# A change to a kernel

A Trainium2 kernel in raw Bass. Each change is traced through the code before it is run; then its result is given, and at the end why.

## The inputs

From the reference program:

~~~python
D_MODEL = 1024
BATCH = 1
SEQ = 512
DEPTH = 2
DEC_BATCH = 8
DEC_SEQ = 8
PAST_LEN = 4096
PAGE_SIZE = 128
N_MIXERS = 2
N_HGRN_LAYERS = (DEPTH + 1) // 2
N_S5_LAYERS = DEPTH // 2
HGRN_HEAD_DIM = 128
HGRN_HEADS = D_MODEL // HGRN_HEAD_DIM
HGRN_CHUNK = 32
S5_GROUP_CH = 16
S5_GROUPS = D_MODEL // S5_GROUP_CH
S5_STATE = 64
S5_DT_MIN = 1e-3
S5_DT_MAX = 1e-1
D_FF = 2816
MACARON_SCALE = 0.5
EPS = 1e-6
GATE_FLOOR = 1e-30
kernel_name = "hgrn2_s5_macaron_hybrid_step"
_drawn_inputs = setup_inputs
def setup_inputs(seed: int = 0) -> dict:
    key = jax.random.key(seed)
    ks = iter(jax.random.split(key, 32))
    f32 = jnp.float32
    def nrm(shape, scale):
        return jax.random.normal(next(ks), shape, f32) * scale
    def gain(shape):
        return 1.0 + nrm(shape, 0.02)
    D, F = D_MODEL, D_FF
    G, GC, P = S5_GROUPS, S5_GROUP_CH, S5_STATE
    H, K = HGRN_HEADS, HGRN_HEAD_DIM
    NA, NB = N_HGRN_LAYERS, N_S5_LAYERS
    return {
        "x_prompt": nrm((BATCH, SEQ, D), 1.0),
        "x_sample": nrm((DEC_BATCH, DEC_SEQ, D), 1.0),
        "state_hgrn": nrm((NA, DEC_BATCH, H, K, K), 0.3),
        "state_s5_re": nrm((NB, DEC_BATCH, G, P), 0.1),
        "state_s5_im": nrm((NB, DEC_BATCH, G, P), 0.1),
        "ln_ffn1": gain((DEPTH, D)),
        "ffn1_w_in": nrm((DEPTH, D, 2 * F), D ** -0.5),
        "ffn1_w_out": nrm((DEPTH, F, D), F ** -0.5),
        "ln_mix": gain((DEPTH, D)),
        "ln_ffn2": gain((DEPTH, D)),
        "ffn2_w_in": nrm((DEPTH, D, 2 * F), D ** -0.5),
        "ffn2_w_out": nrm((DEPTH, F, D), F ** -0.5),
        "hgrn_lb_logits": nrm((DEPTH, D), 0.1),
        "hgrn_w_in": nrm((NA, D, 4 * D), D ** -0.5),
        "hgrn_gnorm": gain((NA, K)),
        "hgrn_w_out": nrm((NA, D, D), D ** -0.5),
        "s5_a_re": -0.5 + nrm((NB, G, P), 0.01),
        "s5_a_im": jnp.pi * jnp.arange(P, dtype=f32) + nrm((NB, G, P), 0.01),
        "s5_log_dt": jax.random.uniform(next(ks), (NB, G), f32, math.log(S5_DT_MIN), math.log(S5_DT_MAX)),
        "s5_b_re": nrm((NB, G, P, GC), (2 * GC) ** -0.5),
        "s5_b_im": nrm((NB, G, P, GC), (2 * GC) ** -0.5),
        "s5_c_re": nrm((NB, G, GC, P), (2 * P) ** -0.5),
        "s5_c_im": nrm((NB, G, GC, P), (2 * P) ** -0.5),
        "s5_d": nrm((NB, D), 1.0),
        "s5_w_glu": nrm((NB, D, 2 * D), D ** -0.5),
        "ln_final": gain((D,)),
    }
def setup_inputs(seed=0):
    import zlib
    import numpy as np
    out = dict(_drawn_inputs(seed))
    spreads = {}
    factors = {'ln_ffn1': 3.681,
     'ln_ffn2': 5.747,
     'hgrn_gnorm': 15.982,
     's5_a_re': 16.727,
     's5_c_re': 24.504,
     's5_c_im': 24.648,
     'ln_final': 7.822}
    for name, (base, spread) in spreads.items():
        noise = np.random.default_rng([zlib.crc32(name.encode()), seed]).standard_normal(out[name].shape)
        drawn = base * np.exp(spread * noise) if base else spread * noise
        out[name] = __import__('jax').numpy.asarray(drawn.astype(out[name].dtype))
    for name, factor in factors.items():
        out[name] = (out[name] * factor).astype(out[name].dtype)
    return out
~~~

## The kernel

This version passes the check below. Parts that the changes do not touch are left out, as marked.

~~~python
from contextlib import ExitStack
import concourse.bass as bass
from concourse import mybir
F32 = mybir.dt.float32
F32R = mybir.dt.float32r
I32 = mybir.dt.int32
U8 = mybir.dt.uint8
ALU = mybir.AluOpType
ACT = mybir.ActivationFunctionType
D_MODEL = 1024
SEQ = 512
DEC_BATCH = 8
DEC_SEQ = 8
D_FF = 2816
HEADS = 8
# ... lines 16 to 22 left out
T = SEQ + SAMPLE
# ... lines 24 to 26 left out
NK = D_MODEL // P
# ... lines 28 to 42 left out
class Phase:
    def __init__(self, kind, name, pairs, kt, cols, at):
        self.kind, self.name, self.pairs, self.kt, self.cols = kind, name, pairs, kt, cols
# ... lines 46 to 49 left out
    def last_use(self, j):
        end = self.tile0 + self.pairs * self.cols
        return (int(self.kind != "glu"), end - 1 + j) if self.cols == 2 else (j, end)
def phases():
    at = {"pair": 0, "tile": 0}
# ... lines 55 to 60 left out
    out.append(Phase("hgrn_in", ("hgrn", 0), HEADS, NK, 2, at))
    out.append(Phase("hgrn_out", ("hgrn", 0), NK // 2, NK, 1, at))
# ... lines 63 to 81 left out
def build_trunk(nc, x_prompt, x_sample, state_hgrn, state_s5_re, state_s5_im, ln_ffn1, ffn1_w_in, ffn1_w_out,
# ... lines 83 to 85 left out
    PH, END = phases()
# ... lines 87 to 100 left out
    h_hi = sb("h_hi", [P, NK, T], F32R)
    h_lo = sb("h_lo", [P, NK, T], F32R)
# ... lines 103 to 150 left out
    o_hi = sb("o_hi", [P, NK, T], F32R)
    o_lo = sb("o_lo", [P, NK, T], F32R)
# ... lines 153 to 157 left out
    v_pad = sb("v_t", [P, T_PAD])
    v_t = v_pad[:, 0:T]
    pre = sb("pre", [P, T])
# ... lines 161 to 194 left out
    def stacked(ct):
        half, c = divmod(ct, NK // 2)
        at = half * ST // 2 + (c % 2) * G_CT
# ... lines 198 to 213 left out
    with ctx:
# ... lines 215 to 268 left out
        vt_full = sem("vt_full")
# ... lines 270 to 286 left out
        o_ready = sem("o_ready")
# ... lines 288 to 322 left out
        up_at, at = {}, 0
        for p in PH:
            if p.kind == "up":
# ... lines 326 to 331 left out
        MAKES = {("down", ("ffn1_0", 1)): 1, ("hgrn_out", ("hgrn", 0)): 2, ("down", ("ffn2_0", 1)): 3,
# ... lines 333 to 350 left out
        def _(sp):
# ... lines 352 to 360 left out
            def w_source(ph, j, i):
                kind, (name, g) = ph.kind, ph.name
                if kind in ("up", "down"):
# ... lines 364 to 366 left out
                if kind == "up":
                    v = w_in[layer].rearrange("(k p) (a f c) -> p k a f c", p=P, a=2, c=P)
                    return [v[:, :, a, i * 2 + (f0 + j), :] for a in range(2)]
                if kind == "down":
                    v = w_out[layer, f0 * P:(f0 + ph.kt) * P].rearrange("(k p) (m c) -> p k m c", p=P, c=P)
                    return [v[:, :, i * 2 + j, :]]
                if kind == "hgrn_in":
                    v = hgrn_w_in[0].rearrange("(k p) (r h c) -> p k r h c", p=P, r=4, c=P)
                    return [v[:, :, 2 * j + a, i, :] for a in range(2)]
                if kind == "hgrn_out":
# ... lines 377 to 379 left out
            def load_pair(ph, i):
                for j in range(2):
# ... lines 382 to 388 left out
                    else:
                        for r in range(2):
                            k0, k1 = r * ph.kt // 2, (r + 1) * ph.kt // 2
                            sp.dma_start(dst[:, 0, k0:k1], src[0][:, k0:k1]).then_inc(w_dma[j], 16)
# ... lines 393 to 430 left out
            for ph in PH:
                makes_s5 = ph.kind == "down" and ph.name[0] == "ffn1_0"
                if ph.kind == "hgrn_in":
# ... lines 434 to 439 left out
                    with sp.Fori(1, HEADS // 2) as i:
# ... lines 441 to 446 left out
                elif makes_s5:
# ... lines 448 to 451 left out
                elif ph.kind == "glu":
# ... lines 453 to 475 left out
                    with sp.Fori(1, ph.pairs) as i:
                        load_pair(ph, i)
                elif ph.kind == "up" and ph.name[0] == "ffn2_0":
                    with sp.Fori(0, NK // 2) as i:
                        load_pair(ph, i)
                        spread_taps(i + ph.name[1] * (NK // 2))
                    with sp.Fori(NK // 2, ph.pairs) as i:
                        load_pair(ph, i)
                else:
                    if ph is PH[0]:
                        load_pair(ph, 0)
                    with sp.Fori(int(ph is PH[0]), ph.pairs) as i:
                        load_pair(ph, i)
                    if ph.kind == "hgrn_out":
                        for h in (HEADS - 2, HEADS - 1):
# ... lines 491 to 502 left out
            for b in range(2):
                sp.wait_ge(s_st[b], 32 * HEADS // 2 + 1)
# ... lines 505 to 524 left out
        def _(act):
# ... lines 526 to 532 left out
            def split(ph, j, i, prev, i_prev):
                if prev is not None:
                    if i_prev is None:
                        s, n = prev.last_use(j)
                        act.wait_ge(full[s], n)
                    elif prev.kind == "glu":
                        for s in range(2):
                            act.wait_ge(full[s], i_prev * 2 + (prev.tile0 + j + 1))
                    elif prev.cols == 2:
                        act.wait_ge(full[1], i_prev * 2 + (prev.tile0 + j + 1))
                    else:
                        act.wait_ge(full[j], i_prev + (prev.tile0 + 1))
                act.wait_ge(w_dma[j], i * 32 + (ph.pair0 * 32 + 32))
                nc.scalar.activation(w_hi[j][:, 0:ph.size], w_raw[j][:, 0:ph.size], ACT.Copy).then_inc(w_hi_done[j], 1)
            def split_next(n, ph, j, i, last):
                if j == 0:
                    if isinstance(i, int) and i == 0:
                        if n and ph.kind != "hgrn_out":
                            split(ph, 1, 0, PH[n - 1], None)
                    else:
                        split(ph, 1, i, ph, i - 1)
                elif not last:
                    split(ph, 0, i + 1, ph, i)
                elif n + 1 < len(PH) and (ph.kind, ph.name) not in MAKES:
                    split(PH[n + 1], 0, 0, ph, None)
            def split_ahead(n, ph, j, last):
                if last and j == 0 and n + 1 < len(PH) and (ph.kind, ph.name) in MAKES:
                    split(PH[n + 1], 0, 0, ph, None)
            def norm_tile(r, m, taken):
# ... lines 562 to 568 left out
                elif fill is not None:
                    nc.scalar.activation(cols(h_hi, m), cols(x, m), ACT.Copy, scale=vec[:, bass.ds(m + gain, 1)])\
# ... lines 571 to 579 left out
            for m in range(NK):
                if m == 2:
                    split(PH[0], 0, 0, None, None)
                if m == 5:
                    split(PH[0], 1, 0, None, None)
                norm_tile(0, m, (x_read, m + 1))
            def ffn_up(n, ph):
                base = up_at[ph.name]
                def unit(i, j, last=False):
                    u = i * 2 + (base + j)
                    t = i * 2 + (ph.tile0 + j)
                    split_next(n, ph, j, i, last)
                    if ph.name[1] == 0 and j == 0 and isinstance(i, int) and i == 0:
                        root(READS[(ph.kind, ph.name)])
                    act.wait_ge(free[0], t + 1)
                    act.wait_ge(g_full, u)
                    nc.scalar.activation(t_s[:], t_a[:], ACT.Silu).then_inc(silu_done, 1)
                    act.wait_ge(g_full, u + 1)
                    act.wait_ge(begun, 1)
                    nc.scalar.activation(cols(g_hi, i * 2 + j), t_g[:], ACT.Copy).then_inc(g_hi_done, 1)
                for j in range(2):
                    unit(0, j)
                with act.Fori(1, ph.pairs - 1) as i:
                    for j in range(2):
                        unit(i, j)
                for j in range(2):
                    unit(ph.pairs - 1, j, last=True)
            def ffn_down(n, ph):
# ... lines 608 to 614 stand in the diff
                            act.wait_ge(ct_full, ct + 1)
                            act.wait_ge(cpart_done, ct)
                            v = ps[:, 7, 0:2 * P].rearrange("p (q g c) -> p q g c", g=2, c=GROUP_CH)
                            o = c_t[:].rearrange("p r s c -> p (r s) c")
                            nc.scalar.activation(o[0:STATE], v[0:STATE, :, 0], ACT.Copy)
                            nc.scalar.activation(o[STATE:P], v[STATE:P, :, 1], ACT.Copy).then_inc(ct_done, 1)
                            act.wait_ge(bl_full, ct + 1)
                            act.wait_ge(wb_st_done, ct * 16)
                            for q in range(2):
                                ins = nc.scalar.activation(wb_st[:, q].rearrange("p s q -> p (s q)"), ps[:, 4 + q, :],
                                                           ACT.Copy)
                            ins.then_inc(wbst_done, 1)
                            act.wait_ge(wbst_done, ct + 1)
                            act.wait_ge(begun, 1)
                            act.dma_start(wb_d[ct], wb_st[:]).then_inc(wb_st_done, 16)
                        else:
                            act.wait_ge(cpart_done, ct + 1)
                            act.wait_ge(begun, 1)
                            act.dma_start(wc_d[ct].rearrange("p r s q -> p (r s) q"),
                                          c_pow[:, :, :, GROUP_CH:].rearrange("p r s q -> p (r s) q"))\
                               .then_inc(wc_st_done, 16)
                    split_ahead(n, ph, j, last)
                    if r is not None:
# ... lines 638 to 650 left out
                with act.Fori(1, ph.pairs - 1) as i:
                    for j in range(2):
                        unit(i, j)
                for j in range(2):
                    unit(ph.pairs - 1, j, last=True)
            def hgrn(n_ph, ph):
                def project_f(n, b):
                    act.wait_ge(free[1], n * 2 + (ph.tile0 + 1))
                    nc.scalar.activation(k_t[b][:], pre[:], ACT.Sigmoid, scale=-1.0).then_inc(sig_done, 1)
                    if not isinstance(n, int) or n:
                        act.wait_ge(qk_done, n * LEVELS - (LEVELS - 2))
                    nc.scalar.activation(f_t[:], pre[:], ACT.Sigmoid).then_inc(sig_done, 1)
                def project_g(n, b):
                    act.wait_ge(free[1], n * 2 + (ph.tile0 + 2))
                    nc.scalar.activation(s_g[b][:], pre[:], ACT.Silu).then_inc(silu_g, 1)
                def take_turned(m, bank_done, dst, done):
                    act.wait_ge(bank_done, m + 1)
                    if not isinstance(m, int) or m:
# ... lines 669 to 671 left out
                def own_values(m):
                    act.wait_ge(vtok_done, m + 1)
                    if not isinstance(m, int) or m:
# ... lines 675 to 685 left out
                        ins = nc.scalar.activation(s_out[b][:, s, :], s_in[b][:, s, :], ACT.Copy, scale=e_t[:, at:at + 1])
                    ins.then_inc(decay_done, 1)
                def squares(m):
                    act.wait_ge(o_full, m + 1)
                    if not isinstance(m, int) or m:
                        act.wait_ge(og_done, m)
                    nc.scalar.activation(sq[:, 0:SEQ], ps[:, 5, :], ACT.Square)
                    nc.scalar.activation(sq[:, SEQ:T], ps[:, 4, 0:SAMPLE], ACT.Square).then_inc(osq_done, 1)
                def head_root(head):
                    act.wait_ge(r_full, head + 1)
                    nc.scalar.activation(halves(sq[:]), ps[:, 6:8, 0:HALF], ACT.Sqrt, scale=1.0 / P, bias=eps_t[:])\
                        .then_inc(osd_done, 1)
                def o_high(head):
                    if head is not None:
                        act.wait_ge(og_done, head + 1)
                        act.wait_ge(begun, 1)
                        nc.scalar.activation(cols(o_hi, head), ssq[:], ACT.Copy).then_inc(o_hi_done, 1)
                def step(n, b, m, turn, before, last=False):
                    if n is not None:
                        if isinstance(n, int) and n == 0:
                            split(ph, 1, 0, PH[n_ph - 1], None)
                            root(READS[(ph.kind, ph.name)])
                        else:
# ... lines 709 to 716 stand in the diff
                        act.wait_ge(wb_st_done, 16 * NK)
# ... lines 718 to 723 stand in the diff
                        else:
                            split(ph, 0, n + 1, ph, n)
                    if m is not None:
                        own_values(m)
# ... lines 728 to 734 stand in the diff
                step(0, 0, None, None, None)
                step(1, 1, 0, 0, None)
                with act.Fori(0, HEADS // 2 - 2) as i:
                    step(i * 2 + 2, 0, i * 2 + 1, i, i * 2)
                    step(i * 2 + 3, 1, i * 2 + 2, i + 1, i * 2 + 1)
                step(HEADS - 2, 0, HEADS - 3, HEADS // 2 - 2, HEADS - 4)
                step(HEADS - 1, 1, HEADS - 2, HEADS // 2 - 1, HEADS - 3, last=True)
                step(None, 0, HEADS - 1, HEADS // 2 - 1, HEADS - 2)
                step(None, 0, None, None, HEADS - 1)
            def s5(n, ph):
                root(4)
                act.wait_ge(sin_full, 1)
                for q in range(2):
                    v = ps[:, 6, 2 * P * q:2 * P * (q + 1)].rearrange("p (b s) -> p b s", s=ST)
                    ins = nc.scalar.activation(s5_s[:, q, :, PROMPT_BLOCKS:].rearrange("p s b -> p b s"), v, ACT.Copy)
                ins.then_inc(sin_done, 1)
                def take_v(ct):
                    act.wait_ge(v_full, ct + 1)
                    b = 4 + 2 * (ct % 2)
                    o = s5_v[:, :, ST_CT * ct:ST_CT * (ct + 1), :].rearrange("p r s n -> p r (s n)")
                    nc.scalar.activation(o, ps[:, b:b + 2, 0:HALF], ACT.Copy).then_inc(v_read, 1)
                for at in range(NK + 2):
                    if at < NK:
# ... lines 758 to 821 left out
                def unit(i, j, last=False):
                    split_next(n, ph, j, i, last)
# ... lines 824 to 827 left out
                    split_ahead(n, ph, j, last)
# ... lines 829 to 831 left out
                with act.Fori(1, ph.pairs - 1) as i:
                    for j in range(2):
                        unit(i, j)
                for j in range(2):
                    unit(ph.pairs - 1, j, last=True)
            for n, ph in enumerate(PH):
                {"up": ffn_up, "down": ffn_down, "hgrn_in": hgrn, "hgrn_out": ffn_down, "glu": s5}[ph.kind](n, ph)
# ... lines 839 to 849 left out
        def _(dve):
            link = Chain(dve, dve_link)
            V = nc.vector
            def norm_tile(r, m):
                gain, fill = NORMS[r]
                if fill is not None:
                    dve.wait_ge(h_hi_done, m + (fill * NK + 1))
                    V.scalar_tensor_tensor(out=cols(h_lo, m), in0=cols(x, m), scalar=vec[:, bass.ds(m + gain, 1)],
                                           in1=f32(cols(h_hi, m)), op0=ALU.mult, op1=ALU.subtract).then_inc(h_ready, 1)
# ... lines 859 to 861 left out
            def rest(ph, j, i):
                dve.wait_ge(w_hi_done[j], i + (ph.pair0 + 1))
                n = ph.size
                V.tensor_tensor(w_lo[j][:, 0:n], w_raw[j][:, 0:n], f32(w_hi[j][:, 0:n]), ALU.subtract)\
                    .then_inc(w_ready[j], 1)
            def rest_next(n, ph, j, i, last):
                if j == 0:
                    if not (isinstance(i, int) and i == 0) or ph.kind != "hgrn_out" and n:
                        rest(ph, 1, i)
                elif not last:
                    rest(ph, 0, i + 1)
                elif n + 1 < len(PH):
                    rest(PH[n + 1], 0, 0)
# ... lines 875 to 886 left out
            for m in range(NK + 1):
# ... lines 888 to 894 left out
                if m == 3:
                    rest(PH[0], 0, 0)
                if m == 6:
                    rest(PH[0], 1, 0)
# ... lines 899 to 1066 left out
            def ffn_up(n, ph):
                base = up_at[ph.name]
                if (ph.kind, ph.name) in READS:
                    reciprocal(READS[(ph.kind, ph.name)])
                def unit(i, j, last=False):
                    u = i * 2 + (base + j)
                    t = i * 2 + (ph.tile0 + j)
                    rest_next(n, ph, j, i, last)
# ... lines 1075 to 1086 left out
                if ph is PH[0]:
# ... lines 1088 to 1090 left out
                    unit(1, 0)
                    bounds()
                    unit(1, 1)
                    step_sizes()
                    unit(2, 0)
                    lambda_bar()
                    unit(2, 1)
                    b_factor()
                    unit(3, 0)
                    powers()
                    unit(3, 1)
                    first = 4
                with dve.Fori(first, ph.pairs - 1) as i:
                    for j in range(2):
                        unit(i, j)
                for j in range(2):
                    unit(ph.pairs - 1, j, last=True)
            def down(n, ph):
                r = MAKES.get((ph.kind, ph.name))
                pieces = ph.kind == "down" and ph.name[0] == "ffn1_0"
                if r is not None:
                    if ph.kind == "hgrn_out":
                        dve.wait_ge(o_ready, HEADS)
# ... lines 1114 to 1120 stand in the diff
                    m = i * 2 + j
                    dve.wait_ge(full[j], i + (ph.tile0 + 1))
                    V.scalar_tensor_tensor(out=halves(cols(x, m)), in0=pair(j), scalar=scale, in1=halves(cols(x, m)),
                                           op0=ALU.mult, op1=ALU.add).then_inc(free[j], 1)
                    if r is not None:
                        norm_tile(r, m)
                link.settle()
                at, per = link.base, 6 + 2 + 5 + 5 if pieces else 0
                if pieces:
                    for j in range(2):
                        unit(0, j)
                    assert link.n == per
                    link.n = 0
                if not pieces:
                    for j in range(2):
                        unit(0, j)
                with dve.Fori(1, ph.pairs - 1) as i:
                    link.base = i * per + at
                    for j in range(2):
                        unit(i, j)
                    assert link.n == per
                    link.n = 0
                link.base = (ph.pairs - 1) * per + at
                for j in range(2):
                    unit(ph.pairs - 1, j, last=True)
# ... lines 1146 to 1148 left out
            def hgrn(n_ph, ph):
# ... lines 1150 to 1153 left out
                def level(m, b, n):
                    dve.wait_ge(sc_full, m * LEVELS + (n + 1))
                    q, k = q_t[b], k_t[b]
                    if n == 0:
                        V.tensor_tensor(q[:], q[:], f_t[:], ALU.mult).then_inc(qk_done, 1)
                    else:
                        if n == 3 and (not isinstance(m, int) or m):
                            dve.wait_ge(decay_done, m)
                        half = HALVINGS[n - 1]
                        span = T if half < DEC_SEQ else SEQ
                        blocks = span // (2 * half)
                        at = {1: None, 2: 0, 4: 288, 8: 432, 16: 504, 32: 536, 64: 552, 128: 560}
                        e = f_t[:, 0:span] if half == 1 else e_t[:, at[half]:at[half] + span // half]
                        e = e.rearrange("p (n h) -> p n h", h=2)
                        out = e_t[:, at[2 * half]:at[2 * half] + blocks]
                        qv = q[:, 0:span].rearrange("p (n h l) -> p n h l", h=2, l=half)
                        kv = k[:, 0:span].rearrange("p (n h l) -> p n h l", h=2, l=half)
                        shape = [P, blocks, half]
                        dve.wait_ge(qk_done, m * LEVELS + n)
                        V.tensor_tensor(qv[:, :, 1], qv[:, :, 1], e[:, :, 0:1].to_broadcast(shape), ALU.mult)
                        V.tensor_tensor(kv[:, :, 0], kv[:, :, 0], e[:, :, 1:2].to_broadcast(shape), ALU.mult)
                        V.tensor_tensor(out, e[:, :, 0], e[:, :, 1], ALU.mult).then_inc(qk_done, 1)
                    dve.wait_ge(begun, 1)
                    if n == 0 and (not isinstance(m, int) or m):
                        dve.wait_ge(o_full, m)
                    dve.wait_ge(sc_read, m * LEVELS + n)
                    shape = [P, CHUNKS, P]
                    ins = V.copy_predicated(score[:, 0:SEQ].rearrange("p (c q) -> p c q", q=P),
                                            masks[:, n, :].unsqueeze(1).to_broadcast(shape),
                                            ps[:, 4 + n % 2, :].rearrange("p (c q) -> p c q", q=P))
                    if n < SAMPLE_LEVELS:
                        ins = V.copy_predicated(score[0:SAMPLE, SEQ:T], masks_s[:, n, :],
                                                ps[0:SAMPLE, 6 + n % 2, 0:SAMPLE])
                    ins.then_inc(sc_read, 1)
                def take(dst, s, n, k):
                    dve.wait_ge(full[s], n * 2 + (ph.tile0 + k + 1))
                    scaled(dst, s).then_inc(free[s], 1)
                def gates(n, b):
                    dve.wait_ge(sig_done, n * 2 + 2)
                    link(V.tensor_scalar(f_t[:], f_t[:], lb_c[:, bass.ds(n, 1)], lb[:, bass.ds(n, 1)], ALU.mult, ALU.add))
                    V.tensor_scalar(f_t[:], f_t[:], GATE_FLOOR, None, ALU.max)
                    V.tensor_scalar(k_t[b][:], k_t[b][:], lb_c[:, bass.ds(n, 1)], None, ALU.mult).then_inc(gates_done, 1)
# ... lines 1196 to 1209 left out
                def tail(m, b):
# ... lines 1211 to 1215 left out
                    dve.wait_ge(o_ready, m)
# ... lines 1217 to 1220 left out
                    V.scalar_tensor_tensor(out=ssq[:, SEQ:T], in0=ps[:, 4, 0:SAMPLE], scalar=gn,
                                           in1=s_g[b][:, SEQ:T], op0=ALU.mult, op1=ALU.mult).then_inc(on_done, 1)
                def invert(head, quarter):
                    if head is not None:
                        dve.wait_ge(osd_done, head + 1)
                        at = slice(quarter * T // 4, (quarter + 1) * T // 4)
                        V.reciprocal(o_rs[:, at], sq[:, at]).then_inc(inv_done, 1)
                def normalise(head):
                    if head is not None:
                        dve.wait_ge(on_done, head + 1)
                        dve.wait_ge(inv_done, head * 4 + 4)
                        V.tensor_tensor(ssq[:], ssq[:], o_rs[:], ALU.mult).then_inc(og_done, 1)
                def o_rest(head):
                    if head is not None:
                        dve.wait_ge(o_hi_done, head + 1)
                        V.tensor_tensor(cols(o_lo, head), ssq[:], f32(cols(o_hi, head)), ALU.subtract).then_inc(o_ready, 1)
                def step(n, b, m, turn, before, last=False):
                    links = int(n is not None) + (CHUNKS - 1 if m is not None else 0)
                    mb = 1 - b
                    if m is not None:
                        level(m, mb, 0)
                        level(m, mb, 1)
                    if n is not None:
# ... lines 1244 to 1278 stand in the diff
                    normalise(before)
# ... lines 1280 to 1286 stand in the diff
                    assert link.n == links, (link.n, links)
                link.settle()
                step(0, 0, None, None, None)
                link.settle()
                step(1, 1, 0, 0, None)
                link.settle()
                at = link.base
                one = 1 + CHUNKS - 1
                with dve.Fori(0, HEADS // 2 - 2) as i:
                    link.base = i * (2 * one) + at
                    step(i * 2 + 2, 0, i * 2 + 1, i, i * 2)
                    link.settle()
                    step(i * 2 + 3, 1, i * 2 + 2, i + 1, i * 2 + 1)
                    link.n = 0
                link.base = at + (HEADS // 2 - 2) * 2 * one
                step(HEADS - 2, 0, HEADS - 3, HEADS // 2 - 2, HEADS - 4)
                link.settle()
                step(HEADS - 1, 1, HEADS - 2, HEADS // 2 - 1, HEADS - 3, last=True)
                link.settle()
                step(None, 0, HEADS - 1, HEADS // 2 - 1, HEADS - 2)
                link.settle()
                step(None, 0, None, None, HEADS - 1)
            def s5(n, ph):
# ... lines 1310 to 1383 left out
                def unit(i, j, last=False):
                    t = i * 2 + (ph.tile0 + j)
                    m = i * 2 + j
                    rest_next(n, ph, j, i, last)
# ... lines 1388 to 1395 left out
                with dve.Fori(1, ph.pairs - 1) as i:
                    for j in range(2):
                        unit(i, j)
                for j in range(2):
                    unit(ph.pairs - 1, j, last=True)
            for n, ph in enumerate(PH):
                {"up": ffn_up, "down": down, "hgrn_in": hgrn, "hgrn_out": down, "glu": s5}[ph.kind](n, ph)
# ... lines 1403 to 1412 left out
        def _(pe):
# ... lines 1414 to 1416 left out
            def sum_tokens(r):
# ... lines 1418 to 1421 left out
                if r == 2:
                    pe.wait_ge(og_done, HEADS)
# ... lines 1424 to 1428 left out
            def product(ph, j, a, i, hi, lo, before=None, part=None):
                k0, k1 = part or (0, ph.kt)
                s, t = (a, i * 2 + (ph.tile0 + j)) if ph.cols == 2 else (j, i + ph.tile0)
                if k0 == 0:
                    pe.wait_ge(w_ready[j], i + (ph.pair0 + 1))
                    pe.wait_ge(free[s], t)
                for k in range(k0, k1):
                    if before is not None:
                        before(k)
                    at = (a * ph.kt + k) * P
                    for n, (w, v) in enumerate(((w_hi, hi), (w_hi, lo), (w_lo, hi))):
                        for h in range(2):
                            ins = M.matmul(ps[:, 2 * s + h, 0:HALF], w[j][:, at:at + P], v[:, k, h * HALF:(h + 1) * HALF],
                                           start=k == 0 and n == 0, stop=k == ph.kt - 1 and n == 2)
                if k1 == ph.kt:
                    ins.then_inc(full[s], 1)
# ... lines 1445 to 1458 left out
            for m in range(NK):
                if m < 2:
                    tokens(NK - 2 + m)
                for a in range(2):
                    product(PH[0], 0, a, 0, h_hi, h_lo, lambda k: pe.wait_ge(h_ready, k + 1), (m, m + 1))
# ... lines 1464 to 1468 left out
            def reads_norm(ph):
                r = READS[(ph.kind, ph.name)]
# ... lines 1471 to 1476 left out
            def ffn_up(ph):
                first = reads_norm(ph) if (ph.kind, ph.name) in READS else None
                for j in range(int(ph is PH[0]), 2):
                    for a in range(2):
                        product(ph, j, a, 0, h_hi, h_lo, first if (j, a) == (0, 0) else None)
                with pe.Fori(1, ph.pairs) as i:
                    for j in range(2):
                        for a in range(2):
                            product(ph, j, a, i, h_hi, h_lo)
# ... lines 1486 to 1506 left out
            def down(ph):
                pieces = ph.name[0] == "ffn1_0"
                made = up_at.get(ph.name, 0)
                def before(k):
                    if ph.kind == "hgrn_out":
                        pe.wait_ge(o_ready, k + 1)
                    elif k == 0:
                        pe.wait_ge(g_ready, made + ph.kt - 1)
                    elif k == ph.kt - 1:
                        pe.wait_ge(g_ready, made + ph.kt)
                hi, lo = (o_hi, o_lo) if ph.kind == "hgrn_out" else (g_hi, g_lo)
                ct0 = ph.name[1] * (NK // 2)
                def pair_of(i, first=None):
# ... lines 1520 to 1522 left out
                    if first is not None and ph.kind == "hgrn_out":
                        begun_at = HEADS - 2
                        product(ph, 0, 0, i, hi, lo, first, (begun_at, HEADS - 1))
                        product(ph, 1, 0, i, hi, lo, None, (begun_at, HEADS - 1))
                        product(ph, 0, 0, i, hi, lo, first, (HEADS - 1, HEADS))
                    else:
                        product(ph, 0, 0, i, hi, lo, first)
                    if pieces:
                        b_turned(i + ct0)
                    product(ph, 1, 0, i, hi, lo, None, (HEADS - 1, HEADS) if begun_at else None)
# ... lines 1533 to 1537 left out
                with pe.Fori(1, ph.pairs) as i:
                    pair_of(i)
            def hgrn(ph):
                def level(m, b, n):
                    if n == 0:
                        if not isinstance(m, int) or m:
                            pe.wait_ge(on_done, m)
                            pe.wait_ge(s_out_done, m)
                        pe.wait_ge(gates_done, m + 1)
                    else:
                        pe.wait_ge(qk_done, m * LEVELS + n)
                    if n >= 2:
                        pe.wait_ge(sc_read, m * LEVELS + (n - 1))
                    for c in range(CHUNKS):
                        at = slice(c * P, (c + 1) * P)
                        ins = M.matmul(ps[:, 4 + n % 2, at], k_t[b][:, at], q_t[b][:, at], start=True, stop=True)
                    if n < SAMPLE_LEVELS:
                        ins = M.matmul(ps[:, 6 + n % 2, 0:SAMPLE], k_pad[b][:, SEQ:T_PAD], q_t[b][:, SEQ:T],
                                       start=True, stop=True)
                    ins.then_inc(sc_full, 1)
# ... lines 1558 to 1561 left out
                def v_turned(m):
                    pe.wait_ge(free[0], m * 2 + (ph.tile0 + 2))
                    pe.wait_ge(sc_read, m * LEVELS + SAMPLE_LEVELS)
                    if not isinstance(m, int) or m:
                        pe.wait_ge(osd_done, m)
                    turned(v_pad, vt_full)
# ... lines 1568 to 1578 left out
                    pe.wait_ge(vseq_done, m + 1)
                    for h in range(2):
                        v = v_seq[:, 4 * h:4 * h + 4, :].rearrange("p b v -> p (b v)")
                        ins = M.matmul(ps[:, 6 + h, :], k_tok[:, CHUNKS, :], v, start=True, stop=True)
                    ins.then_inc(kvs_full, 1)
                def tail(m, b):
                    pe.wait_ge(sc_read, m * LEVELS + LEVELS)
                    pe.wait_ge(chain_done, m + 1)
                    for c in range(CHUNKS):
                        at = slice(c * P, (c + 1) * P)
                        M.matmul(ps[:, 5, at], v_tok[:, c, :], score[:, at], start=True, stop=c == 0)
                        if c:
                            M.matmul(ps[:, 5, at], s_chunk[:, c - 1, :], q_t[b][:, at], start=False, stop=True)
                    pe.wait_ge(decay_done, m + 1)
                    M.matmul(ps[:, 4, 0:SAMPLE], v_tok[:, CHUNKS, :], score[:, SEQ:T], start=True, stop=False)
                    for n in range(DEC_BATCH):
                        at = SEQ + n * DEC_SEQ
                        ins = M.matmul(ps[:, 4, n * DEC_SEQ:(n + 1) * DEC_SEQ], s_in[b][:, n, :],
                                       q_t[b][:, at:at + DEC_SEQ], start=False, stop=n == DEC_BATCH - 1)
                    ins.then_inc(o_full, 1)
                def sums(count):
                    pe.wait_ge(osq_done, count)
                    pe.wait_ge(s_out_done, count)
# ... lines 1602 to 1610 stand in the diff
                            tile, k0 = divmod(done, NK)
# ... lines 1612 to 1620 stand in the diff
                            if at == SAMPLE_LEVELS and (not isinstance(m, int) or m):
                                pe.wait_ge(sc_read, m * LEVELS + SAMPLE_LEVELS)
                                sums(m)
                            if at == SAMPLE_LEVELS + 1:
                                v_turned(m)
                            if at == LEVELS:
                                k_turned(m, 1 - b)
                            if at == LEVELS + 1:
                                chunk_adds(m)
                                sampled_adds(m)
                    if m is not None:
                        tail(m, 1 - b)
                out_ph = PH[PH.index(ph) + 1]
                pe.wait_ge(wbst_done, NK)
# ... lines 1635 to 1645 stand in the diff
                for q in range(2):
                    for h in range(2):
                        at = (2 * q + h) * P
                        ins = turn(ps[:, 6, at:at + P], st_rows[:, q, h])
                ins.then_inc(sin_full, 1)
                pe.wait_ge(sd_done, 5)
                def blocks_first(ct):
                    pe.wait_ge(u_done, ct + 1)
                    if ct:
                        pe.wait_ge(t1_read, ct)
                    for t in range(LIFT):
                        ins = turn(ps[0:BLOCKS, t // 4, (t % 4) * P:(t % 4 + 1) * P], u_t[:, ct, t * BLOCKS:(t + 1) * BLOCKS])
                    ins.then_inc(t1_full, 1)
                def places_first(ct):
                    pe.wait_ge(t1_read, ct + 1)
                    if ct:
                        pe.wait_ge(t2_read, ct)
                    for g in range(G_CT):
                        ins = turn(ps[:, 2 + g // 4, (g % 4) * BLOCKS:(g % 4 + 1) * BLOCKS],
                                   turned[ct % 2][:, g * P:(g + 1) * P], BLOCKS)
                    ins.then_inc(t2_full, 1)
                def block_adds(ct):
                    pe.wait_ge(t2_read, ct + 1)
# ... lines 1669 to 1721 left out
                def glu_part(k0, k1):
                    if k0 == 0:
                        pe.wait_ge(f_done, 2)
                    product(ph, 0, 0, 0, z_hi, z_lo, lambda k: pe.wait_ge(z_ready, k + 1), (k0, k1))
# ... lines 1726 to 1746 left out
                product(ph, 0, 1, 0, z_hi, z_lo)
                for a in (1, 0):
                    product(ph, 1, a, 0, z_hi, z_lo)
                with pe.Fori(1, ph.pairs) as i:
                    for j in range(2):
                        for a in (1, 0):
                            product(ph, j, a, i, z_hi, z_lo)
            for ph in PH:
                {"up": ffn_up, "down": down, "hgrn_in": hgrn, "hgrn_out": down, "glu": s5}[ph.kind](ph)
# ... lines 1756 to 1775 left out
_OUTS = [(1, SEQ, D_MODEL), (DEC_BATCH, DEC_SEQ, D_MODEL), (1, 1, HEADS, P, P), (1, 1, GROUPS, STATE),
         (1, 1, GROUPS, STATE), (1, DEC_BATCH, HEADS, P, P), (1, DEC_BATCH, GROUPS, STATE),
         (1, DEC_BATCH, GROUPS, STATE)]
def kernel(**inputs):
# ... lines 1780 to 1785 left out
    for name in _INS:
        a = _np.ascontiguousarray(inputs[name])
        arrays[f"in_{name}_dram"] = a
        args.append(nc.dram_tensor(f"in_{name}_dram", a.shape, _mybir.dt.from_np(a.dtype), kind="ExternalInput").ap())
    for i, shape in enumerate(_OUTS):
        args.append(nc.dram_tensor(f"out_{i}_dram", shape, F32, kind="ExternalOutput").ap())
# ... lines 1792 to 1794 left out
~~~

## The check

Each version is built for the chip and then run in the instruction-level simulator with its race detector on. The run must end, and the outputs must be finite and agree with the reference within bounds. A version can fail by a data race, a semaphore race, a deadlock, NaN or inf, wrong values, a read of memory that it has not written, or a refusal by the build. The simulator fills memory that was never written with NaN and refuses most reads of bytes that still belong to an earlier tile.

## Change 1, to the kernel above

~~~diff
--- before.py
+++ after.py
@@ -608,7 +608,11 @@
                 r = MAKES.get((ph.kind, ph.name))
                 pieces = ph.kind == "down" and ph.name[0] == "ffn1_0"
                 def unit(i, j, last=False):
-                    split_next(n, ph, j, i, last)
+                    at_once = ph.kind == "hgrn_out" and isinstance(i, int) and i == 0
+                    if at_once and j == 0:
+                        split(ph, 0, 1, ph, 0)
+                    if not at_once:
+                        split_next(n, ph, j, i, last)
                     if pieces:
                         ct = i + ph.name[1] * (NK // 2)
                         if j == 0:
@@ -709,8 +713,10 @@
                             split(ph, 1, n, ph, n - 1)
                     elif m is not None:
                         split(PH[n_ph + 1], 1, 0, ph, None)
-                    if n is not None:
+                    if n is not None and not last:
                         project_f(n, b)
+                    elif n is None and m is not None:
+                        project_g(HEADS - 1, 1)
                     if before is not None:
                         head_root(before)
                     if m is not None:
@@ -718,6 +724,8 @@
                         act.wait_ge(wc_st_done, 16 * NK)
                         act.wait_ge(kz_st_done, 32 * NK)
                         take_turned(m, vt_full, v_tok, vtok_done)
+                    if last:
+                        project_f(n, b)
                     if n is not None:
                         if last:
                             split(PH[n_ph + 1], 0, 0, ph, None)
@@ -728,7 +736,7 @@
                         decayed(m, 1 - b, turn)
                         take_turned(m, kt_full, k_tok, ktok_done)
                     o_high(before)
-                    if n is not None:
+                    if n is not None and not last:
                         project_g(n, b)
                     if m is not None:
                         squares(m)
@@ -1114,7 +1122,11 @@
                     clear_ssq(r)
                 scale = 1.0 if ph.kind == "hgrn_out" else 0.5
                 def unit(i, j, last=False):
-                    rest_next(n, ph, j, i, last)
+                    at_once = ph.kind == "hgrn_out" and isinstance(i, int) and i == 0
+                    if at_once and j == 0:
+                        rest(ph, 0, 1)
+                    if not at_once:
+                        rest_next(n, ph, j, i, last)
                     if pieces and j == 0:
                         b_part(i + ph.name[1] * (NK // 2))
                         c_part(i + ph.name[1] * (NK // 2))
@@ -1244,35 +1256,40 @@
                         take(q_t[b][:], 0, n, 0)
                     if n is not None:
                         rest(ph, 1, n)
-                    elif m is not None:
-                        rest(PH[n_ph + 1], 1, 0)
                     if m is not None:
                         level(m, mb, 2)
                         level(m, mb, 3)
+                    if n is None and m is not None:
+                        take(pre[:], 1, HEADS - 1, 1)
+                    if last:
+                        level(m, mb, 4)
+                        level(m, mb, 5)
                     if n is not None:
                         if not isinstance(n, int) or n:
                             dve.wait_ge(silu_g, n)
                         take(pre[:], 1, n, 0)
-                    if m is not None:
+                    if m is not None and not last:
                         level(m, mb, 4)
+                        if n is None:
+                            rest(PH[n_ph + 1], 1, 0)
                         level(m, mb, 5)
                     invert(before, 0)
-                    if n is not None:
+                    if n is not None and not last:
                         gates(n, b)
                     if m is not None:
                         level(m, mb, 6)
-                    if n is not None:
+                    if n is not None and not last:
                         if not isinstance(n, int) or n:
                             dve.wait_ge(vt_full, n)
                         take(v_t[:], 0, n, 1)
                         invert(before, 1)
-                        if last:
-                            rest(PH[n_ph + 1], 0, 0)
-                        else:
-                            rest(ph, 0, n + 1)
+                        rest(ph, 0, n + 1)
                     if m is not None:
                         level(m, mb, 7)
-                    if n is None:
+                    if last:
+                        gates(n, b)
+                        rest(PH[n_ph + 1], 0, 0)
+                    if n is None or last:
                         invert(before, 1)
                     invert(before, 2)
                     invert(before, 3)
@@ -1280,7 +1297,10 @@
                     if m is not None:
                         chain(m, mb, turn)
                     o_rest(before)
-                    if n is not None:
+                    if last:
+                        dve.wait_ge(vt_full, n)
+                        take(v_t[:], 0, n, 1)
+                    if n is not None and not last:
                         take(pre[:], 1, n, 1)
                     if m is not None:
                         tail(m, mb)
@@ -1602,9 +1622,13 @@
                     for h in range(2):
                         ins = M.matmul(ps[:, 6 + h, 0:HALF], ones[:], sq[:, h * HALF:(h + 1) * HALF], start=True, stop=True)
                     ins.then_inc(r_full, 1)
-                def step(n, b, m):
+                def out_part(j, k0, k1):
+                    product(out_ph, j, 0, 0, o_hi, o_lo, lambda k: pe.wait_ge(o_ready, k + 1), (k0, k1))
+                def step(n, b, m, last=False):
                     first = reads_norm(ph) if isinstance(n, int) and n == 0 else None
                     cuts = (3, 6, 9, 13, 16, 19, 22, 25, 28, 30, 32)
+                    if n is not None and last:
+                        cuts = (2, 4, 6, 9, 11, 13, 16, 18, 20, 22, 24)
                     done = 0
                     for at, cut in enumerate(cuts):
                         while n is not None and done < cut:
@@ -1612,9 +1636,10 @@
                             k1 = min(NK, k0 + cut - done)
                             product(ph, tile // 2, tile % 2, n, h_hi, h_lo, first if tile == 0 else None, (k0, k1))
                             done += k1 - k0
-                        if n is None and at < HEADS - 2:
-                            j, k = divmod(2 * at, HEADS - 2)
-                            product(out_ph, j, 0, 0, o_hi, o_lo, lambda k: pe.wait_ge(o_ready, k + 1), (k, k + 2))
+                        if n is None and at < NK // 2:
+                            product(ph, 1, 1, HEADS - 1, h_hi, h_lo, None, (2 * at, 2 * at + 2))
+                        if n is None and at >= NK // 2:
+                            out_part(*((0, 0, 2), (0, 2, 4), (0, 4, 5), (0, 5, 6), (1, 0, 1), (1, 1, 2), (1, 2, 3))[at - 4])
                         if m is not None:
                             if at < LEVELS:
                                 level(m, 1 - b, at)
@@ -1635,11 +1660,15 @@
                 pe.wait_ge(kz_done, NK)
                 step(0, 0, None)
                 step(1, 1, 0)
-                with pe.Fori(0, HEADS // 2 - 1) as i:
+                with pe.Fori(0, HEADS // 2 - 2) as i:
                     step(i * 2 + 2, 0, i * 2 + 1)
                     step(i * 2 + 3, 1, i * 2 + 2)
+                step(HEADS - 2, 0, HEADS - 3)
+                step(HEADS - 1, 1, HEADS - 2, last=True)
                 step(None, 0, HEADS - 1)
+                out_part(1, 3, 4)
                 sums(HEADS)
+                out_part(1, 4, HEADS - 2)
             def s5(ph):
                 sum_tokens(4)
                 pe.wait_ge(rows_ld, 32)
~~~

### Trace

**Step 1. The hunks.**
- ACT `ffn_down` unit: for `hgrn_out` at i=0, `split(ph, 0, 1, ph, 0)` moves from j=1 to j=0. Touches w_hi[0], w_dma[0], full[0].
- ACT `hgrn.step`: for head 7, `project_f` moves behind `take_turned(vt)`. `project_g(7, 1)` moves to the following step (n None, m=7). Touches pre, k_t[1], f_t, s_g[1], sig_done, silu_g.
- DVE `down` unit: `rest(ph, 0, 1)` moves likewise.
- DVE `step`: in the last step, levels 4 and 5 come before the f take, and gates, `rest` and the v take come later. The g take goes to the None step.
- PE `step`: shorter cuts for head 7. Tile g and nine slices of `hgrn_out` fill step None and the lines after it. The Fori loses a trip, and heads 6 and 7 are unrolled.

**Step 2. Are the PE products still complete?** The Fori runs i=0,1, giving heads 2 to 5; then 6 and 7 follow explicitly. Head 7 has cuts ending at 24, which are tiles 0 (q), 1 (f) and 2 (v), eight k each. Step None runs `product(ph, 1, 1, 7, ..., (2*at, 2*at+2))` for at=0..3: k 0–2, 2–4, 4–6, 6–8, and `k1 == ph.kt` gives the full[1] increment. For at=4..10 the tuple index is 0..6, seven entries. j=0 gets 0–2, 2–4, 4–5, 5–6; j=1 gets 0–1, 1–2, 2–3, then 3–4 and 4–6 after. `down` continues at `begun_at` = 6 for both. Every k appears once, and the start flag is only at k=0.

**Step 3. PSUM banks 0 to 3.** Tile g uses s=1, banks 2 and 3, after `free[1] >= 14+tile0+1`, the f take. `out_part(1, 0, 1)` waits `free[1] >= ` the out phase's tile0, which is tile0+16, so the g take must have finished. `out_part(0, 0, 2)` waits for free[0] at tile0+16, the v take at the end of the last DVE step. Matmul slices of the two groups lie in different banks, so a start on one does not clear the other's bits; the Trainium skill's page on PSUM limits the zero region to one bank.

**Step 4. Can DVE and PE block each other in the last step (n=7, m=6)?**
- DVE does levels 0 and 1, then takes q, needing full[0] = tile0+15. Cuts 2, 4, 6, 9 finish q at at=3, before level 3. PE reaches that after level 2, which needs qk_done 50 and sc_read 49. DVE levels 0 and 1 supply both.
- DVE then does levels 2 to 5. Level 5 needs sc_full 54, from PE at=5. At at=4 `sums(6)` and at at=5 `v_turned(6)` need osd_done 6, from ACT `head_root(5)`, which now precedes `project_f`.
- The f take needs full[1] = tile0+15: cut 16 at at=6, issued before PE level 6. Nothing there needs the f take.
- Levels 6 and 7 follow, at PE at=6 and 7.

**Step 5. Can ACT block in that step?** Its order is split(w1), head_root(5), take vt, project_f(7), split(out, 0), own_values, decayed, kt, o_high(5), squares(6). `project_f` waits free[1], released by the f take after level 5, and qk_done 56−6=50, already met. `split(PH[n_ph + 1], 0, 0, ph, None)` uses `last_use(0)`: full[1] at tile0+15, the f tile, which is finished. DVE `gates` waits sig_done 16, and its `rest` waits w_hi_done[0]; both arise without anything later from DVE. The chain's turned keys and `chunk_adds` come at PE at=8 and 9, which do not ask for gates of head 7. The loop holds no cycle in the printed waits.

**Step 6. The v take after o_rest(5).** DVE waits vt_full 7, from `v_turned(6)`, then full[0] tile0+16. PE finishes v at at=10, before `tail(6)`. v needs free[0] = tile0+15 (q taken) and w_ready[1] (`rest(ph, 1, 7)`, early). PE's tail waits chain_done 7, which DVE produces before the v take. `tail(6)` on DVE waits o_ready 6, given by o_rest(5).

**Step 7. Step None (m=7).** PE level 0 waits on_done 7, s_out_done 7 and gates_done 8; DVE reaches gates and tail in the previous step. The s_out_done producer is left out. ACT opens with `split(out, 1, 0)`: full[1] at tile0+16, ready at PE at=3. DVE runs levels 0 to 3, and `take(pre[:], 1, HEADS - 1, 1)` waits for the same count, issued before PE level 3. ACT `project_g` waits free[1] tile0+16, then head_root(6). DVE level 4, then `rest(PH[n_ph + 1], 1, 0)`, waits w_hi_done[1], done first in ACT's list. PE at=4 asks w_ready[0] (last step) and free[0]. At at=5 it needs osd_done 7, from head_root(6), whose r_full 7 came at at=4. At at=8 it needs w_ready[1], free[1] and o_ready 1, all available. The largest slice index before `down` is k=5, so o_ready 6, from o_rest(5). `sums(HEADS)` follows `out_part(1, 3, 4)` and depends on squares(7), which none of those slices block.

**Step 8. Is any shared buffer overwritten early?** pre: the g take could overwrite f while ACT reads it. Between them stands `gates(7)`, whose `sig_done >= 16` covers both sigmoids. The f take waits silu_g 7. f_t: ACT writes after qk_done 50, and levels 0 and 1 are the last to read f_t before that. s_g[1]: its earlier reader is tail(5), long before the g take that releases `project_g`. tail(7)'s wait for silu_g stands in left-out lines; the increment is issued early. w_hi[1] and w_lo[1]: the split waits for full[1] at the end, so tile g has read them.

**Step 9. Counts.** link: the last step still has one gates link and CHUNKS−1 chain links, gates first; step None has the latter only. `invert(before, 1)` runs once in each case: the not-last block, or `n is None or last`. inv_done therefore stays four a head. silu_g and sig_done each keep their increments in head order.

**Step 10. hgrn_out's first unit.** ACT split waits full[0] ≥ tile0+1 and the second DMA. That product needs o_ready 8, from DVE before `down`, whose ACT half, o_high(7), is in the last `step`. SP's load of pair 1 depends on w_ready of pair 0, done in steps 5 and 7. DVE's `rest` then waits w_hi_done[0]; unit(0, 0)'s add does not feed the split. unit(0, 1) skips both helpers, and unit(1, 0) resumes with j=1, pair 1. Each split and rest occurs once, in order.

**Step 11. Weighing.** The riskiest access is the late g take into `pre`, closed by `dve.wait_ge(sig_done, n * 2 + 2)`; the riskiest wait is ACT's full[1] at tile0+16, met by PE at=3 without ACT. Left-out lines of chain and tail leave some doubt. The forecast is a pass, with a deadlock as the likeliest alternative.

Verdict before the run: it passes the check (chance of passing: 84 in 100).

### Result

The version passed the check. It also gave the right result on a Trainium2 chip.

## Why change 1 passed

A near version deadlocked:

~~~text
DeadlockException: Deadlock detected!
simulate(): machine quiescent with 46 timeline(s) still parked — deadlock:
  core 0 I-10853: parked on SemWait { wait: SyncWait { sync_type: semaphore, id: 172, ant_name: Some("osd_done"), wait_mode: sem_ge_imm, wait_value: Some(6), wait_reg: None }, receive_overhead_ns: 29 }
  core 0 I-10870
~~~

From that version to this one:

~~~diff
--- before.py
+++ after.py
@@ -714,7 +714,7 @@
                     elif m is not None:
                         split(PH[n_ph + 1], 1, 0, ph, None)
-                    if n is not None:
+                    if n is not None and not last:
                         project_f(n, b)
-                    elif m is not None:
+                    elif n is None and m is not None:
                         project_g(HEADS - 1, 1)
                     if before is not None:
@@ -725,4 +725,6 @@
                         act.wait_ge(kz_st_done, 32 * NK)
                         take_turned(m, vt_full, v_tok, vtok_done)
+                    if last:
+                        project_f(n, b)
                     if n is not None:
                         if last:
~~~

The tightest place is ACT's `step` for head 7 (n=7, m=6). The change finishes the f tile later: `cuts` reaches 16 at at=6, and DVE takes f after level 5. At at=5, after level 5, PE runs `v_turned(6)`, which waits `osd_done` 6. ACT's `head_root(5)` gives that count.

In the near version `project_f(7)` stood before `head_root(5)` and waited for `free[1]`, which DVE's f take releases. That take waits for `full[1]`, whose product PE issues at at=6, behind `v_turned(6)`. PE, ACT and DVE thus form a ring. The message's parked wait, `osd_done` with value 6, is very likely that PE wait; instruction ids carry no source line.

Here `if n is not None and not last:` skips the early call, and `if last: project_f(n, b)` stands after `take_turned(m, vt_full, v_tok, vtok_done)`. ACT reaches `head_root(5)` first, and its input `r_full` 6 comes from `sums(6)` at at=4. In the kernel before the change, `cuts` reached 16 at at=4 and f was taken after level 3, both ahead of `v_turned`, so the early `project_f` was safe.

The rule comes from the code: an in-order queue must not wait for something that its own later instruction enables.

The trace in hindsight. The forecast was right. Step 4 decided it: it placed the f product at at=6 and noted that `head_root(5)` "now precedes `project_f`", with step 5 following ACT's list to the end.

Step 4 is false where it says that at at=4 "`sums(6)`" needs "osd_done 6": `sums` waits `osq_done` 6 and `s_out_done` 6; of the two, only `v_turned(6)` waits `osd_done` 6.

The doubts left open in step 11 about the lines of chain and tail, and step 7's unseen producer of `s_out_done`, are settled by the pass. Step 8's wait of tail(7) for `silu_g` and step 10's SP load of pair 1 also rested on left-out lines.

To carry over. When a product or its take is moved later among other waits on an in-order queue, check every consumer on the other engines that stands ahead of an increment which the product's own queue waits for first.
